# A change to a kernel

A Trainium2 kernel in raw Bass. Each change is traced through the code before it is run; then its result is given, and at the end why.

## The inputs

From the reference program:

~~~python
D_MODEL = 2048
BATCH = 1
SEQ = 256
DEPTH = 1
PLE_DIM = 256
CHUNK = 128
SGU_GROUPS = 8
SGU_GROUP_DIM = 128
SGU_WIDTH = SGU_GROUPS * SGU_GROUP_DIM
SB_HEADS = 8
SB_HEAD_DIM = 128
SB_WIDTH = SB_HEADS * SB_HEAD_DIM
Q_BLOCK = 128
FFN_HIDDEN = ((8 * D_MODEL + 3 * 256 - 1) // (3 * 256)) * 256
EPS = 1e-6
IN_COLS = 2 * SGU_WIDTH + 3 * SB_WIDTH + 2 * D_MODEL
N_MEM = 256
D_MIX = D_MODEL
D_CONV = 3 * D_MIX // 8
D_POOL = 3 * D_MIX // 8
D_XATT = D_MIX // 4
CONV_HEAD_DIM = 128
CONV_HEADS = D_CONV // CONV_HEAD_DIM
CONV_WIDTH = 3
POOL_WINDOWS = (2, 4, 8, 16)
POOL_GROUPS = len(POOL_WINDOWS)
POOL_GROUP_DIM = D_POOL // POOL_GROUPS
XATT_HEADS = 4
XATT_HEAD_DIM = D_XATT // XATT_HEADS
D_FF = ((8 * D_MODEL // 3 + 255) // 256) * 256
FFN_CONV_WIDTH = 3
D_IN = 3 * D_CONV + D_POOL + D_XATT
_drawn_inputs = setup_inputs
def setup_inputs(seed=0):
    out = dict(first_inputs(seed))
    for name, value in second_inputs(seed + 1).items():
        if name != "x":
            out[name + "_2"] = value
    return out
def setup_inputs(seed=0):
    import zlib
    import numpy as np
    out = dict(_drawn_inputs(seed))
    spreads = {}
    factors = {'sgu_norm_g': 4.246,
     'q_norm_g': 6.023,
     'k_norm_g': 6.213,
     'ple_norm_g': 6.022,
     'g_mem_2': 8.0,
     'pool_scale_2': 8.798,
     'ffn_conv_b_2': 26.861,
     'g_ffn_2': 5.13}
    for name, (base, spread) in spreads.items():
        noise = np.random.default_rng([zlib.crc32(name.encode()), seed]).standard_normal(out[name].shape)
        drawn = base * np.exp(spread * noise) if base else spread * noise
        out[name] = __import__('jax').numpy.asarray(drawn.astype(out[name].dtype))
    for name, factor in factors.items():
        out[name] = (out[name] * factor).astype(out[name].dtype)
    return out
~~~

## The kernel

This version passes the check below. Parts that the changes do not touch are left out, as marked.

~~~python
from contextlib import ExitStack
import numpy as np
import concourse.bass as bass
from concourse import mybir
P = 128
T = 256
D = 2048
FF = 5632
KF = FF // P
EPS = 1e-6
RAW = 4
RING = 4
# ... lines 13 to 29 left out
MIX_ORDER = (12, 14, 0, 6, 8, 10, 2, 4)
class Queue:
# ... lines 32 to 36 left out
    def wait(self, tokens):
        for token in tokens:
# ... lines 39 to 44 left out
            if self.waited.get(sem.name, 0) < value:
                self.waited[sem.name] = value
                self.ops.append(lambda e, s=sem, v=value: e.wait_ge(s, v))
    def do(self, fn, *tokens):
        self.wait(tokens)
        self.n += 1
        self.ops.append(lambda e: fn(e).then_inc(self.sem, 1))
        return (self.sem, self.n)
    def plain(self, fn, *tokens):
        self.wait(tokens)
# ... lines 55 to 58 left out
class Loads:
    def __init__(self, queue):
        self.queue = queue
        self.count = {}
    def load(self, sem, dst, src, *tokens):
        self.count[sem.name] = self.count.get(sem.name, 0) + 16
        self.queue.plain(lambda e: e.dma_start(dst, src).then_inc(sem, 16), *tokens)
        return (sem, self.count[sem.name])
class Parts:
    def __init__(self, hi, lo, n):
        self.hi = hi
        self.lo = lo
        self.ready = [None] * n
class Chunk:
    def __init__(self, kind, after):
        self.kind = kind
        self.after = after
        self.drained = []
        self.last = None
        self.done = None
def two_block_kernel(nc, t, out):
    with ExitStack() as ctx:
        def sem(name):
            return ctx.enter_context(nc.semaphore(name))
# ... lines 83 to 89 left out
        ps = ctx.enter_context(nc.psum_tensor("ps", [P, 8, 512], F32))
# ... lines 91 to 108 left out
        X = view("X", [P, 2, D], o_x)
# ... lines 110 to 118 left out
        Z = view("Z", [P, 1024], o_z)
        YQ = Y.rearrange("p (q g c j) -> p q g c j", q=4, g=2, c=4)
        ZT = Z.rearrange("p (a g c j) -> p c g a j", a=4, g=2, c=4)
        ZA = Z.rearrange("p (a e) -> p a e", a=4)
        TA = tmp[:, 0:1024]
        ST = TA.rearrange("p (b c) -> p b c", b=2)
        TB = tmp[:, 1024:2048]
# ... lines 126 to 131 left out
        RT = small[:, 0:2]
# ... lines 133 to 147 left out
        x1g = parts("x1g", o_a, o_a + 16384, 16)
        x2g = parts("x2g", o_a, o_a + 16384, 16)
        x4g = parts("x4g", o_a, o_a + 16384, 16)
        K = 1024
# ... lines 152 to 163 left out
        merged = parts("merged", o_b, o_b + 16 * K, 16)
# ... lines 165 to 173 left out
        mix = parts("mix", o_b + 32 * K, o_b + 48 * K, 16)
# ... lines 175 to 182 left out
        rows2 = view("rows2", [P, 2, 512], o_b + 84 * K)
# ... lines 184 to 188 left out
        s_turn = [sem(f"s_turn{i}") for i in range(4)]
        s_rows = [sem(f"s_rows{i}") for i in range(2)]
        rows_out = nc.dram_tensor("rows", (2, P, 1024), F32, kind="Internal").ap()
        sp = Queue(sem("s_sp"))
        pe = Queue(sem("s_pe"))
        act = Queue(sem("s_act"))
        dve = Queue(sem("s_dve"))
        gp = Queue(sem("s_gp"))
        loads = Loads(sp)
        moves = Loads(gp)
        def gain(name, i):
            return cst[:, COL[name] + i:COL[name] + i + 1]
        granules = []
# ... lines 202 to 208 stand in the diff
                chunk.bank = 2 * (len(chunks) % 2)
                chunks.append(chunk)
# ... lines 211 to 224 stand in the diff
            b = chunk.bank
            return ps[:, b, :], ps[:, b + 1, :]
        def fold(sq, first, *tokens):
            k = dve.do(lambda e: e.tensor_tensor(sq[:, 0:512], sq[:, 0:512], sq[:, 512:1024], ALU.add), *tokens)
            if first:
                return dve.do(lambda e: e.tensor_tensor(part[:], sq[:, 0:T], sq[:, T:2 * T], ALU.add), k,
# ... lines 231 to 233 left out
        def norm_sum(p_tok, norm):
            for b in range(2):
                norm["sum"] = pe.do(lambda e, b=b: e.matmul(ps[:, 6, b:b + 1], part[:, b * P:(b + 1) * P],
                                                            one, start=True, stop=True), p_tok, bank_free[6])
            part_tok["pe"] = norm["sum"]
        def norm_end(step, norm):
            rt = norm["rt"]
            def root():
                v = dve.do(lambda e: e.tensor_scalar(vt, ps[:, 6, 0:2], 1.0 / D, EPS, ALU.mult, ALU.add), norm["sum"])
                bank_free[6] = v
                norm["v"] = act.do(lambda e: e.activation(rt, vt, ACT.Sqrt), v)
# ... lines 245 to 268 left out
        def spread(step, j, src, src_tok, gname, dest, free, norm, gap=4):
            got = {}
            def first():
# ... lines 272 to 275 left out
                got["sq"] = act.do(lambda e: e.activation(TB, src[:, 4 * j:4 * j + 4, :].rearrange("p k t -> p (k t)"),
                                                          ACT.Square), part_tok.get("tb"))
            def second():
                for i, c in enumerate(range(4 * j, 4 * j + 4)):
                    dest.ready[c] = dve.do(lambda e, c=c: e.scalar_tensor_tensor(
                        dest.lo[:, c, :], src[:, c, :], gain(gname, c), dest.hi[:, c, :].bitcast(F32),
                        ALU.mult, ALU.subtract), got["hi"][i])
                got["part"] = part_tok["tb"] = fold(TB, j == 0, got["sq"])
            def third():
                norm_sum(got["part"], norm)
            at(step, first)
            at(step + 1, second)
            if j == 3:
                at(step + gap, third)
                norm_end(step + gap, norm)
        part_tok = {}
        def stage_rows(chunk, dst, scale, *tokens):
            tok = [act.do(lambda e, b=b: e.activation(dst[:, b, :], banks(chunk)[b], ACT.Copy, scale=scale[:, b:b + 1]),
                          chunk.done, *tokens) for b in range(2)]
# ... lines 295 to 301 stand in the diff
                done = dve.do(lambda e, b=b: e.transpose(YQ[:, :, b].rearrange("p q c j -> p c q j"),
# ... lines 303 to 312 stand in the diff
        def split_turned(dest, c, tok):
            for h in range(2):
                hi_, lo_ = (tiles(x[:, c:c + 4, :])[:, :, h] for x in (dest.hi, dest.lo))
                hi = act.do(lambda e, o=hi_, h=h: e.copy(o, ZT[:, :, h]), tok)
                lo = dve.do(lambda e, o=lo_, i=hi_, h=h: e.tensor_tensor(o, ZT[:, :, h], i.bitcast(F32), ALU.subtract), hi)
            turned["z"] = lo
            for k in range(c, c + 4):
                dest.ready[k] = lo
        def turn_now(src, tok, bk):
            for c in range(4):
                for b in range(2):
                    at_ = (c % 2) * T + b * P
                    done = pe.do(lambda e, c=c, b=b, at_=at_: e.transpose(
                        ps[:, bk + c // 2, at_:at_ + P], src[:, b, c * P:(c + 1) * P], ident[:]),
                        tok, bank_free[bk], bank_free[bk + 1], got_mats["ident"])
            return done
        def turned_tile(bk, c):
            return ps[:, bk + c // 2, (c % 2) * T:(c % 2 + 1) * T]
# ... lines 331 to 343 stand in the diff
                for i in range(4):
                    c = 4 * n + i
                    src = turned_tile(6, i) if soon else ZT[:, i:i + 1]
                    as_src = (lambda v, c=c: v[:, c, :]) if soon else (lambda v, c=c: tiles(v[:, c:c + 1, :]))
                    hi = act.do(lambda e, c=c, s=src, f=as_src: e.activation(f(dest.hi), s, ACT.Copy, scale=gain(gname, c)),
                                g["t"], free())
                    if soon and i % 2 == 0:
                        first = (c, src, as_src)
                        continue
                    for c, src, as_src in ((first, (c, src, as_src)) if soon else ((c, src, as_src),)):
                        for h in range(1 if soon else 2):
                            half = (lambda v: v) if soon else (lambda v, h=h: v[:, 0, h])
                            dest.ready[c] = dve.do(lambda e, c=c, s=src, f=as_src, h=half: e.scalar_tensor_tensor(
                                h(f(dest.lo)), h(s), gain(gname, c), h(f(dest.hi).bitcast(F32)), ALU.mult, ALU.subtract),
                                hi)
                if soon:
                    bank_free[6] = bank_free[7] = [hi, dest.ready[c]]
                else:
                    turned["z"] = [hi, dest.ready[c]]
            at(s + 1, a)
            at(s + (3 if soon else 8), b)
            if n == 3:
                at(s + 3, lambda: rows_root(norm))
                at(s + 4, lambda: rows_invert(norm))
        def residual(gname, dest, norm, free, n):
            def after(s, chunk):
                tok = [dve.do(lambda e, b=b: e.tensor_tensor(
                    X[:, b, 512 * n:512 * n + 512], banks(chunk)[b], X[:, b, 512 * n:512 * n + 512], ALU.add),
                    chunk.done, got_mats["x"]) for b in range(2)]
                chunk.drained = list(tok)
                unfold(s, n, tok, gname, dest, free, norm)
# ... lines 375 to 385 stand in the diff
        t_zero = dve.do(lambda e: e.memset(warm[:], 0.0))
        t_one = dve.do(lambda e: e.memset(one, 1.0))
        pe.wait([t_zero, t_one])
        for i in range(WARM):
            pe.plain(lambda e: e.matmul(ps[:, 0, 0:P], warm[:], warm[:], start=True, stop=True))
        t_attn = loads.load(s_attn, cst[:, 0:16], t["cst"][:, 0:16])
        t_x = []
        def load_x(j):
            t_x.append(loads.load(s_in[j], XT[:, 2 * j:2 * j + 2, :], t["xt"][:, 2 * j:2 * j + 2, :]))
# ... lines 395 to 432 left out
        def after_vsgu(n):
            def after(s, chunk):
                sl = slice(512 * n, 512 * n + 512)
                g = {}
                s = s + 4 if n == 0 else s
                tok = []
                def z():
                    for b in range(2):
                        tok.append(act.do(lambda e, b=b: e.activation(VS[:, b, sl], banks(chunk)[b],
                                                                      ACT.Gelu_apprx_tanh, scale=RT[:, b:b + 1]),
                                          chunk.done, norm1["tok"]))
                    chunk.drained = list(tok)
                at(s, z)
                ss = SS[:, 8 * n:8 * n + 8]
                sv = SV[:, 8 * n:8 * n + 8]
                def a():
                    g["sq"] = act.do(lambda e: e.activation(TA.rearrange("p (b c) -> p b c", b=2), VS[:, :, sl],
                                                            ACT.Square), tok)
                def b():
                    k = dve.do(lambda e: e.tensor_reduce(ss, TA.rearrange("p (g c) -> p g c", c=P), AX_X, ALU.add),
                               g["sq"])
                    g["s"] = dve.do(lambda e: e.tensor_scalar(sv, ss, 1.0 / P, EPS, ALU.mult, ALU.add), k)
                def c():
                    g["v"] = act.do(lambda e: e.activation(ss, sv, ACT.Sqrt), g["s"])
                def d():
                    g["r"] = inverse(ss, sv, SW[:, 0:8], g["v"])
                    for b in range(2):
                        v = VS[:, b, sl].rearrange("p (g c) -> p g c", c=P)
                        vs_tok[n] = dve.do(lambda e, b=b, v=v: e.tensor_tensor(
                            v, v, ss[:, 4 * b:4 * b + 4].unsqueeze(2).broadcast_to([P, 4, P]), ALU.mult), g["r"], tok)
                at(s + 1, a)
                at(s + 2, b)
                at(s + 3, c)
                at(s + 4, d)
            return after
        vs_tok = {}
        u_tok = {}
        def after_u(n):
            def after(s, chunk):
                rows = rows1[n]
                g = {}
                def a():
                    g["u"] = [act.do(lambda e, b=b: e.activation(rows[:, b, :], banks(chunk)[b], ACT.Gelu_apprx_tanh,
                                                                 scale=RT[:, b:b + 1]), chunk.done, norm1["tok"])
# ... lines 477 to 483 stand in the diff
                                                                           ZT[:, :, h]), g["t"]) for h in range(2)]
                a()
                at(s + 1, b)
                at(s + 8, c)
            return after
        rows_tok = {}
        def load_sgu():
            loads.load(s_misc, WS[:], t["ws"])
            loads.load(s_misc, tri[:], t["tri"])
            got_mats["ident"] = loads.load(s_ident, ident[:], t["ident"])
            got_mats["ws"] = loads.load(s_misc, BS[:], t["bs"].partition_broadcast(P))
# ... lines 495 to 498 left out
        bank_free = {4: None, 5: None, 6: None, 7: None}
        def sgu_pair(step, q):
# ... lines 501 to 531 left out
        def after_qk(dst, g_ap, n):
            def after(s, chunk):
                rows = rows1[n]
                g = {}
                def a():
                    g["sq"] = [act.do(lambda e, b=b: e.activation(TB[:, 512 * b:512 * b + 512], banks(chunk)[b],
                                                                  ACT.Square, scale=RT[:, b:b + 1]),
                                      chunk.done, part_tok["tb"]) for b in range(2)]
                def b():
                    k = dve.do(lambda e: e.tensor_reduce(HS, TB.rearrange("p (g c) -> p g c", c=P), AX_X, ALU.add), g["sq"])
                    part_tok["tb"] = k
                    g["s"] = dve.do(lambda e: e.tensor_scalar(HV, HS, 1.0 / P, EPS, ALU.mult, ALU.add), k)
                def c():
                    g["v"] = act.do(lambda e: e.activation(HR, HV, ACT.Sqrt), g["s"])
                def d():
                    k = inverse(HR, HV, HW, g["v"])
                    k = dve.do(lambda e: e.tensor_tensor(
                        HR.rearrange("p (b h) -> p b h", b=2), HR.rearrange("p (b h) -> p b h", b=2),
                        RT.unsqueeze(2).broadcast_to([P, 2, 4]), ALU.mult), k)
                    g["r"] = [dve.do(lambda e, b=b: e.tensor_tensor(
                        rows[:, b, :].rearrange("p (h c) -> p h c", c=P), banks(chunk)[b].rearrange("p (h c) -> p h c", c=P),
                        HR[:, 4 * b:4 * b + 4].unsqueeze(2).broadcast_to([P, 4, P]), ALU.mult), k, rows_tok[n])
# ... lines 554 to 560 stand in the diff
                                                                      ZT[:, :, h], ACT.Copy, scale=g_ap),
                                          g["t"], got_mats["gq"]) for h in range(2)]
                    qk_tok.append(turned["z"])
                a()
                at(s + 1, b)
                at(s + 2, c)
                at(s + 3, d)
                at(s + 4, f)
                at(s + 11, h)
            return after
        qk_tok = []
        va_tok = []
        def after_va(n):
            def after(s, chunk):
                sl = slice(512 * n, 512 * n + 512)
                tok = [act.do(lambda e, b=b: e.activation(VA[:, b, sl], banks(chunk)[b], ACT.Copy,
                                                          scale=RT[:, b:b + 1]), chunk.done) for b in range(2)]
                chunk.drained = list(tok)
                va_tok.extend(tok)
            return after
        sg_tok = {}
        def after_gate(n):
            def after(s, chunk):
                chunk.drained = sg_tok[n] = [act.do(lambda e, b=b: e.activation(
                    SG[:, n, b, :], banks(chunk)[b], ACT.Sigmoid, scale=RT[:, b:b + 1]), chunk.done,
                    vs_tok[1], u_tok[1], rows_tok[1]) for b in range(2)]
# ... lines 587 to 601 left out
        for n in range(8):
            last_in = gemm_chunk(t["w_in"], "N", h1, pairs16, after_gate(n), 10 + n)
        LT = tmp[:, 0:384]
        def head(step, h):
# ... lines 606 to 632 left out
                g["lo"] = dve.do(lambda e: e.tensor_tensor(TL[:], LM, TH[:].bitcast(F32), ALU.subtract), g["hi"])
            def f3():
                pe.wait([g["lo"], bank_free[5]])
# ... lines 636 to 655 left out
            def f8():
                hi = dve.do(lambda e: e.tensor_copy(yb.hi[:, h, :], ps[:, 6, 0:T]), g["o"])
                yb.ready[h] = dve.do(lambda e: e.tensor_tensor(yb.lo[:, h, :], ps[:, 6, 0:T],
                                                               yb.hi[:, h, :].bitcast(F32), ALU.subtract), hi)
                bank_free[6] = yb.ready[h]
            for i, f in zip((0, 1, 3, 4, 5, 7, 8, 9, 10, 12, 13), (f0, f1, f2, f2a, f2b, f3, f4, f5, f6, f7, f8)):
                at(step + i, f)
# ... lines 663 to 665 left out
        def after_ua(n):
            def after(s, chunk):
                chunk.drained = ua_tok[n] = [dve.do(lambda e, b=b: e.tensor_tensor(
                    SG[:, n, b, :], banks(chunk)[b], SG[:, n, b, :], ALU.mult), chunk.done, sg_tok[n]) for b in range(2)]
            return after
        ua_tok = {}
        def after_ub(n):
            def after(s, chunk):
                tok = [dve.do(lambda e, b=b: e.tensor_tensor(ST[:, b, :], banks(chunk)[b], SG[:, 4 + n, b, :], ALU.mult),
                              chunk.done, sg_tok[4 + n], head_tok[("o", 7)], head_tok["lt"], st_tok.get("free"))
                       for b in range(2)]
                chunk.drained = list(tok)
# ... lines 678 to 700 stand in the diff
        pairs8 = (0, 2, 4, 6)
# ... lines 702 to 709 stand in the diff
                h0 = T * (n % 2)
                def z():
                    g["s"] = [act.do(lambda e, b=b: e.activation(ST[:, b, h0:h0 + T], banks(chunk)[b][:, 0:T], ACT.Silu,
                                                                 scale=RT[:, b:b + 1]),
                                     chunk.done, norm2["tok"], st_tok.get("free")) for b in range(2)]
                    g["m"] = [dve.do(lambda e, b=b: e.scalar_tensor_tensor(
                        ST[:, b, h0:h0 + T], banks(chunk)[b][:, T:2 * T], RT[:, b:b + 1], ST[:, b, h0:h0 + T], ALU.mult,
# ... lines 717 to 723 stand in the diff
                z()
                if n % 2:
                    at(s + 1, a)
# ... lines 727 to 733 stand in the diff
                              residual("ple", x2g, norm3, lambda: last_ffn.done, n), n)
        def late_loads():
            got_mats["pr"] = loads.load(s_late, PR[:], t["p"], out1.done)
            got_mats["mr"] = loads.load(s_mem, MR[:], t["mem"], out1.done)
        late_at = len(granules) + RING
        at(late_at, late_loads)
        def split_p():
            got_mats["phi"] = act.do(lambda e: e.copy(pp.hi[:], PR[:]), got_mats["pr"])
        def split_p2():
            pp.ready[0] = pp.ready[1] = dve.do(lambda e: e.tensor_tensor(pp.lo[:], PR[:], pp.hi[:].bitcast(F32),
                                                                         ALU.subtract), got_mats["phi"])
# ... lines 745 to 747 left out
        def after_pgate(n):
            def after(s, chunk):
                def z():
                    chunk.drained = gate_tok[n] = [act.do(lambda e, b=b: e.activation(
                        ST[:, b, :], banks(chunk)[b], ACT.Sigmoid, scale=RT[:, b:b + 1]), chunk.done, norm3["tok"],
                        st_tok["free"]) for b in range(2)]
                z()
            return after
        def after_ple(n):
            def after(s, chunk):
                def a():
                    tok = [dve.do(lambda e, b=b: e.tensor_tensor(ST[:, b, :], banks(chunk)[b], ST[:, b, :], ALU.mult),
                                  chunk.done, gate_tok[n]) for b in range(2)]
                    chunk.drained = list(tok)
                    bank_free[4] = bank_free[5] = tok
                    xs = X[:, :, 512 * n:512 * n + 512]
                    xt = st_tok["free"] = dve.do(lambda e: e.tensor_tensor(xs, xs, ST, ALU.add), tok)
# ... lines 765 to 773 stand in the diff
            def after(s, chunk):
                g = {}
# ... lines 776 to 782 stand in the diff
                    turned["z"] = []
                    for i, (what, j) in enumerate(uses):
                        if what == "u":
                            tok = conv_tok[j] = dve.do(lambda e, i=i, j=j: e.tensor_tensor(
                                tiles(CU[:, j:j + 1, :]), ZT[:, 2 * i:2 * i + 1], ZT[:, 2 * i + 1:2 * i + 2], ALU.mult),
                                g["t"])
                        elif what == "cb":
                            for h in range(2):
                                tok = dve.do(lambda e, i=i, j=j, h=h: e.tensor_tensor(
                                    tiles(CU[:, j:j + 2, :])[:, :, h], ZT[:, 2 * i:2 * i + 2, h],
                                    tiles(CW[:, j:j + 2, :])[:, :, h], ALU.mult), g["t"], conv_tok[j], conv_tok[j + 1])
                            conv_tok[j] = tok
                        else:
                            for h in range(2):
                                tok = act.do(lambda e, i=i, what=what, j=j, h=h: e.copy(
# ... lines 798 to 819 stand in the diff
            kv_tok["v"] = [act.do(lambda e, b=b: e.activation(VX[:, b, :], banks(chunk)[b], ACT.Copy,
                                                              scale=RTM[:, b:b + 1]), chunk.done, normm["tok"])
                           for b in range(2)]
            chunk.drained = list(kv_tok["v"])
        gemm_chunk(t["w_kv"], "N", mg, pairs16, after_z(99, ((KX, 0), (KX, 2)), RTM, normm), 0)
        kv_last = gemm_chunk(t["w_kv"], "N", mg, pairs16, after_vx, 1)
        CW = Z2[:, 0:6, :]
        CU = Z2[:, 6:12, :]
        z_first = (((Z1, 0), (Z1, 2)), ((Z1, 4), (Z1, 6)), ((Z1, 8), ("u", 0)))
        first_z = [gemm_chunk(t["w_in2"], "N", x3g, pairs16, after_z(n, z_first[n], RT, norm4), n) for n in range(3)]
        x_at = first_z[0].last + RING + 9
        pool_at = first_z[2].last + RING + 9
        SC = float(P) ** -0.5
        xt_tok = {}
        def xhead(step, h):
# ... lines 835 to 887 left out
        def pool_tile(step, i):
# ... lines 889 to 891 left out
            def a():
                k0 = dve.do(lambda e: e.tensor_tensor(W1[:, 1:], v[:, 1:], v[:, 0:T - 1], ALU.add),
# ... lines 894 to 897 left out
            def widen(which):
                for f in which:
                    src, dst, sh = g["at"]
# ... lines 901 to 905 left out
            def a3():
                src = g["at"][0]
# ... lines 908 to 925 left out
        def conv_taps(step, j):
# ... lines 927 to 930 left out
            def b():
                o = dve.do(lambda e: e.scalar_tensor_tensor(CW[:, j, 1:], CU[:, j, 0:T - 1], gain("conv", 6 + j),
                                                            CW[:, j, 1:], ALU.mult, ALU.add), g["o"])
                conv_tok[j] = dve.do(lambda e: e.scalar_tensor_tensor(CW[:, j, 2:], CU[:, j, 0:T - 2], gain("conv", j),
                                                                      CW[:, j, 2:], ALU.mult, ALU.add), o)
            at(step, a)
            at(step + 1, b)
        def conv_split(step, j):
            g = {}
            def a():
                g["hi"] = act.do(lambda e: e.copy(mix.hi[:, j:j + 2, :], CU[:, j:j + 2, :]), conv_tok[j])
            def b():
                mix.ready[j] = mix.ready[j + 1] = dve.do(lambda e: e.tensor_tensor(
                    mix.lo[:, j:j + 2, :], CU[:, j:j + 2, :], mix.hi[:, j:j + 2, :].bitcast(F32), ALU.subtract), g["hi"])
            at(step, a)
            at(step + 1, b)
        z_uses = ((("u", 1), ("u", 2)), (("u", 3), ("u", 4)), (("u", 5), ("cb", 0)), (("cb", 2), ("cb", 4)))
        for n in range(4):
            ch = gemm_chunk(t["w_in2"], "N", x3g, pairs16, after_z(3 + n, z_uses[n], RT, norm4), 3 + n)
            for i, (what, j) in enumerate(z_uses[n]):
# ... lines 951 to 957 stand in the diff
                bk = banks(chunk)
                for c in range(3):
                    src = bk[c // 2][:, (c % 2) * T:(c % 2 + 1) * T]
                    m = 6 + 3 * q + c
                    hi = dve.do(lambda e, src=src, m=m, c=c: e.tensor_scalar(mix.hi[:, m, :], src,
                                                                             gain("pscale", 3 * q + c), None,
                                                                             ALU.mult), chunk.done)
                    mix.ready[m] = dve.do(lambda e, src=src, m=m, c=c: e.scalar_tensor_tensor(
                        mix.lo[:, m, :], src, gain("pscale", 3 * q + c), mix.hi[:, m, :].bitcast(F32),
                        ALU.mult, ALU.subtract), hi)
                chunk.drained = [mix.ready[6 + 3 * q + 2]]
                bank_free[chunk.bank] = bank_free[chunk.bank + 1] = chunk.drained
            return after
# ... lines 971 to 979 stand in the diff
                F = ps[:, bk:bk + 2, :].rearrange("p b (k t) -> p (b k) t", k=2)
                C = TB.rearrange("p (k t) -> p k t", k=4)
                g = {}
                def z():
                    g["st"] = stage_rows(chunk, ST, RT, norm5["tok"], st_tok.get("free"))
                def y():
                    g["t"] = st_tok["free"] = turn_now(ST, g["st"], bk)
                hi = act2.hi[:, 2 * n:2 * n + 2, :].rearrange("p k t -> p (k t)")
                lo = act2.lo[:, 2 * n:2 * n + 2, :].rearrange("p k t -> p (k t)")
# ... lines 989 to 1012 left out
                def h():
                    tk = dve.do(lambda e: e.tensor_tensor(lo, TB[:, 0:512], hi.bitcast(F32), ALU.subtract), g["hi"])
# ... lines 1015 to 1029 left out
        def after_down(n):
            def after(s, chunk):
# ... lines 1032 to 1077 left out
        def multiply(i):
            chunk, _, operand, k0, first, last = granules[i]
# ... lines 1080 to 1082 left out
            if first and chunk.before is not None:
                assert chunk.before.drained
                need.append(chunk.before.drained)
# ... lines 1086 to 1095 left out
            if chunk.kind == "N":
                order = [(a, b) for a in range(2) for b in range(2)]
# ... lines 1098 to 1145 left out
        while s < steps or todo:
# ... lines 1147 to 1153 left out
            elif s < total:
                free = pe_tok[s - RING] if s >= RING else None
# ... lines 1156 to 1189 left out
def stream(w, order=None):
# ... lines 1191 to 1257 left out
~~~

## The check

Each version is built for the chip and then run in the instruction-level simulator with its race detector on. The run must end, and the outputs must be finite and agree with the reference within bounds. A version can fail by a data race, a semaphore race, a deadlock, NaN or inf, wrong values, a read of memory that it has not written, or a refusal by the build. The simulator fills memory that was never written with NaN and refuses most reads of bytes that still belong to an earlier tile.

## Change 1, to the kernel above

~~~diff
--- before.py
+++ after.py
@@ -202,7 +202,7 @@
         todo = {}
         def at(step, fn):
             todo.setdefault(step, []).append(fn)
-        def gemm_chunk(src, kind, operand, order, after=None, index=0, bank=None, between=()):
+        def new_chunk(kind, after, bank=None):
             chunk = Chunk(kind, after)
             if bank is None:
                 chunk.before = chunks[-2] if len(chunks) > 1 else None
@@ -211,14 +211,30 @@
             else:
                 chunk.bank = bank
                 chunk.before = None
-            for i, k0 in enumerate(order):
-                for fn in (f for j, f in between if j == i):
-                    fn()
-                granules.append((chunk, src[index, i], operand, k0, i == 0, i == len(order) - 1))
-            chunk.last = len(granules) - 1
-            if after is not None:
-                at(chunk.last + RING, lambda s=chunk.last + RING: after(s, chunk))
             return chunk
+        def add_granules(chunk, src, operand, order, index, i0, i1):
+            for i in range(i0, i1):
+                granules.append((chunk, src[index, i], operand, order[i], i == 0, i == len(order) - 1))
+            if i1 == len(order):
+                chunk.last = len(granules) - 1
+                if chunk.after is not None:
+                    at(chunk.last + RING, lambda s=chunk.last + RING: chunk.after(s, chunk))
+        def gemm_chunk(src, kind, operand, order, after=None, index=0, bank=None):
+            chunk = new_chunk(kind, after, bank)
+            add_granules(chunk, src, operand, order, index, 0, len(order))
+            return chunk
+        def gemm_pair(src, operand, order, afters, within=None, then=(None, None)):
+            pair = [new_chunk("N", after) for after in afters]
+            for n in range(2):
+                add_granules(pair[n], src, operand, order, n, 0, 2)
+                if n == 0 and within is not None:
+                    within()
+                add_granules(pair[n], src, operand, order, n, 2, 6)
+            for n in range(2):
+                add_granules(pair[n], src, operand, order, n, 6, 8)
+                if then[n] is not None:
+                    then[n]()
+            return pair[1]
         pairs16 = tuple(range(0, 16, 2))
         chunks = []
         def banks(chunk):
@@ -295,7 +311,7 @@
             chunk.drained = list(tok)
             return tok
         turned = {"n": 0, "y": [], "z": []}
-        def turn(src, *tokens):
+        def turn(step, src, *tokens):
             n = turned["n"]
             turned["n"] += 1
             for b in range(2):
@@ -303,10 +319,13 @@
                                                          src[:, b, :].rearrange("p (c q j) -> p c q j", c=4, q=4)),
                               *tokens, turned["y"])
             there = moves.load(s_rows[n % 2], rows_out[n % 2], Y[:], done)
-            for q in range(4):
-                back = moves.load(s_turn[n % 4], ZA[32 * q:32 * q + 32],
-                                  rows_out[n % 2, :, 256 * q:256 * q + 256].rearrange("(a i) e -> i a e", a=4),
-                                  there, turned["z"])
+            back = []
+            def bring():
+                for q in range(4):
+                    back[:] = [moves.load(s_turn[n % 4], ZA[32 * q:32 * q + 32],
+                                          rows_out[n % 2, :, 256 * q:256 * q + 256].rearrange("(a i) e -> i a e", a=4),
+                                          there, turned["z"])]
+            at(step + 2, bring)
             turned["y"] = there
             turned["rows"] = done
             return back
@@ -331,13 +350,14 @@
         def tiles(x):
             return x.rearrange("p c (g a j) -> p c g a j", g=2, a=4)
         def unfold(s, n, tok, gname, dest, free, norm):
+            s += norm["late"][n]
             g = {}
             xs = X[:, :, 512 * n:512 * n + 512]
-            soon = n == 3 and norm is not norm4
+            soon = n == 3 and norm is norm5
             def a():
                 squares(n, tok, norm)
                 if not soon:
-                    g["t"] = turn(xs, tok)
+                    g["t"] = turn(s + 1, xs, tok)
             def b():
                 if soon:
                     g["t"] = turn_now(xs, tok, 6)
@@ -375,11 +395,11 @@
             return after
         st_tok = {}
         norm1 = {"rt": RT}
-        norm2 = {"rt": RT}
-        norm3 = {"rt": RT}
-        norm4 = {"rt": RT}
+        norm2 = {"rt": RT, "late": (0, 4, 2, 0)}
+        norm3 = {"rt": RT, "late": (0, 0, 0, 0)}
+        norm4 = {"rt": RT, "late": (0, 3, 0, 0)}
         normm = {"rt": RTM}
-        norm5 = {"rt": RT}
+        norm5 = {"rt": RT, "late": (0, 4, 2, 0)}
         norm6 = {"rt": RT}
         LSET = "natural_log_exp_and_others"
         act.plain(lambda e: e.preload_act_table_set("gelu_apprx_tanh_and_others"))
@@ -477,7 +497,7 @@
                               for b in range(2)]
                     chunk.drained = g["u"]
                 def b():
-                    g["t"] = turn(rows, g["u"])
+                    g["t"] = turn(s + 1, rows, g["u"])
                     rows_tok[n] = turned["rows"]
                 def c():
                     u_tok[n] = turned["z"] = [act.do(lambda e, h=h: e.copy(tiles(U[:, 4 * n:4 * n + 4, :])[:, :, h],
@@ -554,7 +574,7 @@
                         for b in range(2)]
                     chunk.drained = g["r"]
                 def f():
-                    g["t"] = turn(rows, g["r"])
+                    g["t"] = turn(s + 4, rows, g["r"])
                     rows_tok[n] = turned["rows"]
                 def h():
                     turned["z"] = [act.do(lambda e, h=h: e.activation(tiles(dst[:, 4 * n:4 * n + 4, :])[:, :, h],
@@ -678,23 +698,10 @@
                 m = dve.do(lambda e: e.tensor_tensor(ST, ST, SG[:, n, :, :], ALU.add), tok, ua_tok[n])
                 g = {}
                 def a():
-                    g["t"] = turn(ST, m)
+                    g["t"] = turn(s + 1, ST, m)
                     st_tok["free"] = turned["rows"]
-                def now():
-                    done = st_tok["free"] = turn_now(ST, m, 6)
-                    for i in range(2):
-                        c = 4 * n + 2 * i
-                        hi_ = merged.hi[:, c:c + 2, :].rearrange("p k t -> p (k t)")
-                        lo_ = merged.lo[:, c:c + 2, :].rearrange("p k t -> p (k t)")
-                        hi = act.do(lambda e, i=i, hi_=hi_: e.copy(hi_, ps[:, 6 + i, :]), done)
-                        tk = dve.do(lambda e, i=i, hi_=hi_, lo_=lo_: e.tensor_tensor(
-                            lo_, ps[:, 6 + i, :], hi_.bitcast(F32), ALU.subtract), hi)
-                        merged.ready[c] = merged.ready[c + 1] = bank_free[6 + i] = tk
                 def b():
                     split_turned(merged, 4 * n, g["t"])
-                if n == 3:
-                    at(s + 2, now)
-                    return
                 at(s + 1, a)
                 at(s + 8, b)
             return after
@@ -702,8 +709,10 @@
         for n in range(4):
             gemm_chunk(t["w_up_a"], "N", ya, pairs8, after_ua(n), n)
             gemm_chunk(t["w_up_b"], "N", yb, pairs8, after_ub(n), n)
-        for n in range(4):
-            gemm_chunk(t["w_o"], "N", merged, pairs16, residual("ffn", x1g, norm2, lambda: last_in.done, n), n)
+        after_o = [residual("ffn", x1g, norm2, lambda: last_in.done, n) for n in range(4)]
+        gemm_pair(t["w_o"], merged, pairs16, after_o[:2])
+        for n in range(2, 4):
+            gemm_chunk(t["w_o"], "N", merged, pairs16, after_o[n], n)
         def after_ffn1(n):
             def after(s, chunk):
                 g = {}
@@ -717,7 +726,7 @@
                         ALU.mult), g["s"][b], chunk.done) for b in range(2)]
                     chunk.drained = g["s"] + g["m"]
                 def a():
-                    g["t"] = turn(ST, g["m"])
+                    g["t"] = turn(s + 1, ST, g["m"])
                     st_tok["free"] = turned["rows"]
                 def b():
                     split_turned(act1, 2 * n - 2, g["t"])
@@ -727,7 +736,8 @@
                     at(s + 11, b)
             return after
         pairs44 = tuple(range(0, 44, 2))
-        for n in range(22):
+        gemm_pair(t["w_ffn_in"], x1g, pairs16, [after_ffn1(0), after_ffn1(1)])
+        for n in range(2, 22):
             last_ffn = gemm_chunk(t["w_ffn_in"], "N", x1g, pairs16, after_ffn1(n), n)
         for n in range(4):
             out1 = gemm_chunk(t["w_ffn_out"], "N", act1, pairs44,
@@ -765,9 +775,13 @@
                     unfold(s, n, xt, "mix", x3g, lambda: out1.done, norm4)
                 a()
             return after
-        for n in range(4):
-            last_pg = gemm_chunk(t["w_ple_gate"], "N", x2g, pairs16, after_pgate(n), n)
+        def ple_product(n):
             gemm_chunk(t["w_ple"], "N", pp, (0,), after_ple(n), n, 4)
+        gemm_pair(t["w_ple_gate"], x2g, pairs16, [after_pgate(0), after_pgate(1)],
+                  then=[lambda n=n: ple_product(n) for n in range(2)])
+        for n in range(2, 4):
+            gemm_chunk(t["w_ple_gate"], "N", x2g, pairs16, after_pgate(n), n)
+            ple_product(n)
         z_tok = {}
         conv_tok = {}
         def after_z(name, uses, scale, norm):
@@ -776,7 +790,7 @@
                 def a():
                     g["st"] = stage_rows(chunk, rows2, scale, norm["tok"], rows2_tok.get("free"))
                 def b():
-                    g["t"] = turn(rows2, g["st"])
+                    g["t"] = turn(s + 1, rows2, g["st"])
                     rows2_tok["free"] = turned["rows"]
                 def c():
                     z_tok[name] = []
@@ -798,22 +812,12 @@
                                     tiles(what[:, j:j + 2, :])[:, :, h], ZT[:, 2 * i:2 * i + 2, h]), g["t"])
                             z_tok[name].append(tok)
                         turned["z"].append(tok)
-                def now():
-                    done = rows2_tok["free"] = turn_now(rows2, g["st"], 6)
-                    for i, (what, j) in enumerate(uses):
-                        bank_free[6 + i] = conv_tok[j] = dve.do(lambda e, i=i, j=j: e.tensor_tensor(
-                            CU[:, j:j + 2, :].rearrange("p k t -> p (k t)"), ps[:, 6 + i, :],
-                            CW[:, j:j + 2, :].rearrange("p k t -> p (k t)"), ALU.mult),
-                            done, conv_tok[j], conv_tok[j + 1])
                 at(s, a)
-                if name == 6:
-                    at(s + 2, now)
-                    return
                 at(s + 1, b)
                 at(s + 8, c)
             return after
         rows2_tok = {}
-        for j, step in enumerate((5, 12, 21, 30)):
+        for j, step in enumerate((5, 10, 18, 30)):
             spread(late_at + step, j, MR, lambda: got_mats["mr"], "mem", mg, lambda: out1.done, normm)
         kv_tok = {}
         def after_vx(s, chunk):
@@ -951,7 +955,7 @@
                 if what == "u":
                     conv_taps(ch.last + RING + 9 + i, j)
                 else:
-                    conv_split(ch.last + RING + (3 if n == 3 else 9), j)
+                    conv_split(ch.last + RING + 9, j)
         conv_taps(first_z[2].last + RING + 9, 0)
         def after_pool(q):
             def after(s, chunk):
@@ -971,9 +975,10 @@
         def pool_product(q):
             gemm_chunk(t["pool_w"], "P", pool, (3 * q,), after_pool(q), q, 4)
         pool_product(0)
-        for n in range(4):
-            gemm_chunk(t["w_out"], "N", mix, MIX_ORDER, residual("ffn2", x4g, norm5, lambda: None, n), n,
-                       between=((2, lambda: pool_product(1)),) if n == 0 else ())
+        after_out = [residual("ffn2", x4g, norm5, lambda: None, n) for n in range(4)]
+        gemm_pair(t["w_out"], mix, MIX_ORDER, after_out[:2], within=lambda: pool_product(1))
+        for n in range(2, 4):
+            gemm_chunk(t["w_out"], "N", mix, MIX_ORDER, after_out[n], n)
         def after_ffn2(n):
             def after(s, chunk):
                 bk = 4 + 2 * (n % 2)
~~~

### Trace

1. The hunks in order.
- `gemm_chunk` splits into `new_chunk` and `add_granules`, and `gemm_pair` interleaves two chunks over PSUM banks 0-1 and 2-3.
- `turn` gets a step and defers its four return DMAs to `step + 2` (Z, `s_turn`, `rows_out`).
- `unfold` shifts by `norm["late"][n]`, and `soon` remains only for norm5.
- `late` tables are added to norm2 to norm5.
- Every printed `turn` call passes its step (`unfold`, u, qk, up_b, ffn1, z).
- The `now` forms (banks 6-7) of `after_ub` and `after_z` go.
- `w_o`, `w_ffn_in`, `w_ple_gate` and `w_out` begin with a pair.
- The `spread` steps become 5, 10, 18, 30, and the last `conv_split` moves to +9.

2. Granule order of a pair. `add_granules` gives c0[0:6], c1[0:6], c0[6:8], c1[6:8]. From base b, c0.last = b+13 and c1.last = b+15; c2 spans b+16 to b+23 and c3 spans b+24 to b+31. With RING = 4 the `after` calls fall at b+17, b+19, b+27 and b+35. First and last flags use `i == 0` and `i == len(order) - 1`, so each fires once per chunk.

3. Do the two open accumulation groups harm each other? The Trainium skill (PSUM) says that a first matmul clears written bits over its own 2 KiB bank. `chunk.bank = 2 * (len(chunks) % 2)` gives consecutive chunks banks 0-1 and 2-3. The groups share no bank. Pool and ple chunks pass `bank=4`, which does not disturb the alternation.

4. Is bank reuse recorded in time? c2's `before` is `chunks[-2]` = c0, drained at step b+17, while c2's first granule is b+16. `assert chunk.before.drained` needs `multiply` to be recorded at least one step late, after that step's todo. The main loop is left out, but the passing code shows the same deficit. `pool_product(0)` is granule w-1, so its `after` is at w+3; `pool_product(1)` on the same bank 4 is granule w+2.

5. A second measure of that lag comes from data. In the passing code `mix.ready[9]` is set by the pool(1) `after` at w+6, yet MIX_ORDER position 4 (tiles 8, 9) is granule w+5. Likewise `mix.ready[0]`: chunk z5 ends at w-10, `conv_split` starts at w+3, its `b` runs at w+4, and the granule for k0 = 0 is w+3. The passing schedule therefore tolerates a granule whose token is recorded one step after its own index, and a deficit of one closes.

6. Z in the `w_o` pair. norm2 `late` (0, 4, 2, 0) makes s = b+17, 23, 29, 35. Turns are at s+1 = 18, 24, 30, 36; brings at 20, 26, 32, 38; readers at s+8 = 25, 31, 37, 43. Could a bring precede the recording of the previous reader? 25 < 26, 31 < 32, 37 < 38: each time `turned["z"]` is current, since `bring` reads it when it runs. The last up_b has s = b+3, bring at b+6, reader at b+11, all before 20.

7. Is `rows_out[n % 2]` rewritten while a return still reads it? Turns are at least five steps apart, so the gp queue keeps there(n), back(n), there(n+1), back(n+1), there(n+2). back(n+1) waits for `turned["z"]`, whose reader waited for back(n). The DMA page does not order two DMAs on a queue, but these semaphore waits do. Each turn gives `s_turn[n % 4]` four increments of 16, as before.

8. `back` is a list, empty until `bring`. Every printed reader with a visible step runs five steps after it (s+8 against s+3, s+11 against s+6), and lists are already accepted as tokens, as in `g["u"]`. No reader passes an empty wait.

9. Operands of `w_o` and `w_ffn_in`. merged 12-15 are ready at b+11; c0[6] is granule b+12. x1g tiles 0-3, 4-7, 8-11, 12-15 are ready at b+25, 31, 37, 43. The next pair starts at b+32: tile 8 is granule b+36, ready at 37, a deficit of one (step 5); tile 12 is b+44, after 43.

10. ffn1 pair, base f: z runs at f+17 and f+19 into separate halves of ST, and the turn is at f+20. Chunk 2 writes ST at f+27, waiting on `st_tok["free"]` set at 20. Chunk 3 brings at f+38; the previous reader is at f+30. Closed.

11. ple pair, base p: ple granules fall at p+14, 17, 26, 35, gates' `after` at p+17, 20, 29, 38, ple `after` at p+18, 21, 30, 39. ST goes gate0 17, ple0 18, gate1 20 (waiting on `free` from 18), ple1 21. ple1's bank 4 is freed at 18 against granule 17, a deficit of one. norm4 `late` gives turns 19, 25, 31, 40, brings 21, 27, 33, 42, readers 26, 32, 38, 47; no overlap. x2g tile 12 is ready at p+11 for granule p+12.

12. `spread` with `late_at` = p+4 writes TB at p+9, 14, 22, 34 and folds one step later. `squares` runs at p+19, 25, 31, 40, never between a write and its fold. The body of `squares` is left out; its steps at least do not interleave.

13. `w_out`, base w, has pool(1) at w+2. z6 ends at w-2: turn w+3, bring w+5, reader w+10, `conv_split` w+11 and ready at w+12. Tile 2 is c0[6] = granule w+13. z5's Z reader at w+2 precedes the bring. norm5's shifts repeat step 6 one granule later; its n = 3 goes through banks 6-7 by `turn_now`, with no Z.

14. Names: `last_pg` disappears and no printed line reads it. `unfold` needs `late`; its printed callers use norm2, norm3, norm4 and norm5, all given one. No new operand shape or engine appears; up_b 3 and z6 reuse the branch of their sibling chunks.

15. Weighing. The riskiest accesses are the one-step deficits (c2 reusing c0's banks, x1g tile 8 and ple1 on bank 4 among them). The passing pool(1) chunk and `mix.ready[9]` show that the lag covers them. The Z overwrite closes by 25 < 26 and its repeats. No fault was found; the forecast is a pass, with the unseen loop as the remaining doubt.

Verdict before the run: it passes the check (chance of passing: 85 in 100).

### Result

The version passed the check. It also gave the right result on a Trainium2 chip.

## Why change 1 passed

A near version failed with a data race:

~~~text
RaceCondition: Single-core race (core 0)
WRITE(Z_61) without proper synchronization with prior op READ(Z_61) which is Activation instruction #338, but this WRITE is only synchronized with Activation instructions through #334. The current op is SDMA packets on SWDGE queue 0 (qPoolDynamic) engines 0,1,2,3,4,5,6,7,8,9,10,11,12,13,14,15 (#56 on engine 0).
Prior Instruction I-2743 : ACT Activation wait:S[s_turn2]>=192 out=[dt.float32r@x1g_hi_64_set:[[4096, 128], [1, 256]]] in=[dt.float32@Z_61_set:[[1024, 128], [128, 2], [256, 4], [1, 32]], 0, dt.float32@cst_53_set+26:[[603, 128], [1, 1]], 0] func=ActivationFunctionType.Copy  update:S[s_act]++1
[cut]
~~~

From that version to this one (the hunks that bear on the fault; 5 others are left out):

~~~diff
--- before.py
+++ after.py
@@ -312,5 +312,5 @@
             return tok
         turned = {"n": 0, "y": [], "z": []}
-        def turn(src, *tokens):
+        def turn(step, src, *tokens):
             n = turned["n"]
             turned["n"] += 1
@@ -320,8 +320,11 @@
                               *tokens, turned["y"])
             there = moves.load(s_rows[n % 2], rows_out[n % 2], Y[:], done)
-            for q in range(4):
-                back = moves.load(s_turn[n % 4], ZA[32 * q:32 * q + 32],
-                                  rows_out[n % 2, :, 256 * q:256 * q + 256].rearrange("(a i) e -> i a e", a=4),
-                                  there, turned["z"])
+            back = []
+            def bring():
+                for q in range(4):
+                    back[:] = [moves.load(s_turn[n % 4], ZA[32 * q:32 * q + 32],
+                                          rows_out[n % 2, :, 256 * q:256 * q + 256].rearrange("(a i) e -> i a e", a=4),
+                                          there, turned["z"])]
+            at(step + 2, bring)
             turned["y"] = there
             turned["rows"] = done
@@ -355,5 +358,5 @@
                 squares(n, tok, norm)
                 if not soon:
-                    g["t"] = turn(xs, tok)
+                    g["t"] = turn(s + 1, xs, tok)
             def b():
                 if soon:
~~~

In the `w_o` pair, chunk 1 finishes two granules after chunk 0, and `"late": (0, 4, 2, 0)` puts the `unfold` turns at b+18, 24, 30, 36 and the Z readers at b+25, 31, 37, 43. Each later turn is thus recorded one step before the previous reader.

The near version issued the return DMAs inside `turn`, so `turned["z"]` still held an older token. Its message shows the result: a SWDGE write of Z against an Activation read, #338, into `x1g_hi`, with the write ordered only through #334. The message does not name the writing `turn`. The count `s_turn2>=192` is three uses of 64, and likely the reader is chunk 0 at b+25 and the writer is chunk 1's returns, recorded at b+24.

Here `at(step + 2, bring)` records the returns at b+20, 26, 32, 38, and `bring` reads `turned["z"]` when it runs. The previous readers, at b+25, 31 and 37, are then in it. The rule comes from the code: a wait can only name a token already recorded. The same immediate returns stood in the passing kernel, where `w_o` chunks came eight granules apart and chunk 3 used `turn_now`, so each reader was recorded before the next `turn`.

The trace in hindsight. Step 6 decided it: 25 < 26, 31 < 32, 37 < 38 recount correctly, and the near run shows the failure that this order prevents. Step 8 is false in "Every printed reader with a visible step runs five steps after it": the `after_ffn1` reader is at s+11 against a bring at s+3, eight steps; its conclusion stands. Steps 4, 5, 9 and 11 rest on the left-out main loop for the lag that covers a one-step deficit; the passing result settles that for these schedules. Step 12 leaves the body of `squares` unseen. The other numbers recount correctly.

To carry over. When a reordering of chunks brings two users of one buffer closer together, compare the step at which each overwriting DMA takes its wait tokens with the step at which the previous reader's token is recorded.
